# A change to a kernel

A Trainium2 kernel in raw Bass for eight cores. Each change is traced through the code before it is run; then its result is given, and at the end why.

## The inputs

From the reference program:

~~~python
D_MODEL = 1024
BATCH = 8
SEQ = 4096
DEPTH = 1
HEAD_DIM = 64
MIX_WIDTH = D_MODEL
ATTN_WIDTH = MIX_WIDTH // 2
SGU_WIDTH = MIX_WIDTH - ATTN_WIDTH
N_Q_HEADS = ATTN_WIDTH // HEAD_DIM
N_KV_HEADS = 2
Q_PER_KV = N_Q_HEADS // N_KV_HEADS
KV_WIDTH = N_KV_HEADS * HEAD_DIM
N_SGU_HEADS = 8
SGU_HEAD_DIM = SGU_WIDTH // N_SGU_HEADS
WINDOW = 128
BLOCK = 128
CHUNK = 128
NORM_EPS = 1e-5
NEG_INF = -1e30
SPLIT_SIZES = (ATTN_WIDTH, KV_WIDTH, KV_WIDTH, ATTN_WIDTH, SGU_WIDTH, SGU_WIDTH, SGU_WIDTH)
IN_WIDTH = sum(SPLIT_SIZES)
kernel_name = "hybrid_swa_sink_gmlp_parallel_heads"
def setup_inputs(seed: int = 0) -> dict:
    key = jax.random.key(seed)
    ks = jax.random.split(key, 12)
    f32 = jnp.float32
    x = jax.random.normal(ks[0], (BATCH, SEQ, D_MODEL), f32)
    norm_g = 1.0 + 0.02 * jax.random.normal(ks[1], (DEPTH, D_MODEL), f32)
    w_in = jax.random.normal(ks[2], (DEPTH, D_MODEL, IN_WIDTH), f32) * D_MODEL ** -0.5
    b_in = 0.02 * jax.random.normal(ks[3], (DEPTH, IN_WIDTH), f32)
    attn_sinks = 0.5 * jax.random.normal(ks[4], (DEPTH, N_Q_HEADS), f32)
    sgu_ln_g = 1.0 + 0.02 * jax.random.normal(ks[5], (DEPTH, SGU_WIDTH), f32)
    sgu_ln_b = 0.02 * jax.random.normal(ks[6], (DEPTH, SGU_WIDTH), f32)
    sgu_w = jax.random.normal(ks[7], (DEPTH, N_SGU_HEADS, CHUNK, CHUNK), f32) * CHUNK ** -0.5
    sgu_b = 1.0 + 0.02 * jax.random.normal(ks[8], (DEPTH, N_SGU_HEADS, CHUNK), f32)
    w_out = jax.random.normal(ks[9], (DEPTH, MIX_WIDTH, D_MODEL), f32) * MIX_WIDTH ** -0.5
    b_out = 0.02 * jax.random.normal(ks[10], (DEPTH, D_MODEL), f32)
    final_norm_g = 1.0 + 0.02 * jax.random.normal(ks[11], (D_MODEL,), f32)
    return {"x": x, "norm_g": norm_g, "w_in": w_in, "b_in": b_in,
            "attn_sinks": attn_sinks, "sgu_ln_g": sgu_ln_g, "sgu_ln_b": sgu_ln_b,
            "sgu_w": sgu_w, "sgu_b": sgu_b, "w_out": w_out, "b_out": b_out,
            "final_norm_g": final_norm_g}
~~~

## The kernel

This version passes the check below. Parts that the changes do not touch are left out, as marked.

~~~python
from contextlib import ExitStack
import numpy as np
import ml_dtypes
import concourse.bass as bass
import concourse.mybir as mybir
from concourse.bass_utils import run_bass_kernel_spmd
F32 = mybir.dt.float32
BF16 = mybir.dt.bfloat16
AF = mybir.ActivationFunctionType
ALU = mybir.AluOpType
D = 1024
T = 4096
NCORES = 8
NT = T // 128
NS = T // 512
INW = 2816
EPS = 1e-5
NCB = 22
CB_Q, CB_K, CB_V, CB_U, CB_VS, CB_ZS, CB_ZA = 0, 4, 5, 6, 10, 14, 18
FM = [0, 1, 2, 3, 4, 6, 7, 8, 9, 14, 15, 16, 17, 18, 19, 20, 21]
PA_G, PA_BIAS, PA_ID, PA_W = 0, 8, 25, 89
PB_SINK, PB_LNB, PB_LNG, PB_BV, PB_MZ, PB_MT, PB_MC, PB_W = 0, 4, 8, 12, 140, 204, 236, 300
PH_GELU, PH_SILU, PH_EXP = 0, 1, 2
PH_FUNC = (AF.Gelu, AF.Silu, AF.Exp)
LAT = 0.10
LAT_PE = 0.18
LAT_DMA = 1.6
DMA_US_PER_KB = 1.024 / 310.0
TABLE_US = 1.5
MODE_US = 0.10
ZERO = (12, 3, 3, 3)
TIE = 0.2
class Bank:
    def __init__(self, cls, size=1):
        self.cls, self.size = cls, size
        self.at = None
        self.users = []
        self.left = 0
class Op:
    __slots__ = ("alts", "deps", "alloc", "uses", "prio", "phase", "gate", "mode", "dsem", "kb", "n", "left", "outs",
                 "eng", "fn", "fin", "index", "dval", "nready", "final", "after", "port", "lat")
    def __init__(self):
        self.outs = []
        self.fin = None
        self.final = False
class Graph:
    def __init__(self):
        self.ops = []
        self.lw = {}
        self.rd = {}
    def op(self, eng, fn, reads=(), writes=(), cost=0.1, prio=0.0, alloc=(), uses=(), phase=None, gate=None, mode=None,
           dsem=None, kb=0, final=False, after=(), port=False, lat=LAT_DMA):
        o = Op()
        o.port, o.lat = port, lat
        o.alts = eng if isinstance(eng, dict) else {eng: (cost, fn)}
        deps = {}
        for k in reads:
            if k in self.lw:
                deps[id(self.lw[k])] = self.lw[k]
        for k in writes:
            if k in self.lw:
                deps[id(self.lw[k])] = self.lw[k]
            for r in self.rd.get(k, ()):
                deps[id(r)] = r
        for b in uses:
            w = b.users[0]
            deps[id(w)] = w
        o.deps = list(deps.values())
        o.after = tuple(after)
        o.alloc, o.uses = tuple(alloc), tuple(uses)
        for b in o.alloc:
            b.users.append(o)
        for b in o.uses:
            b.users.append(o)
        o.prio, o.phase, o.gate, o.mode, o.dsem, o.kb = prio, phase, gate, mode, dsem, kb
        o.n = len(self.ops)
        o.final = final
        for k in reads:
            self.rd.setdefault(k, []).append(o)
        for k in writes:
            self.lw[k] = o
            self.rd[k] = []
        self.ops.append(o)
        return o
class Scheduler:
    ENGS = ("pe", "act", "dve", "pool", "sp")
    CAPS = {"S": 4, "V": 2, "P": 4}
    PLACES = {"S": (0,), "V": (4, 6), "P": (6, 7, 5, 4)}
    def __init__(self, graph, warm, warmed):
        self.g, self.warm, self.warmed = graph, warm, warmed
    def run(self):
# ... lines 92 to 112 left out
        mode = [None]
        port = [0.0, None]
        def now_ready(o):
            t = 0.0
            for d in o.deps:
                e = d.eng
                lat = 0.0 if (e == "pe" and "pe" in o.alts) else LAT_PE if e == "pe" else LAT
                t = max(t, d.fin + lat)
            o.nready = t
            for e in o.alts:
                avail[e].append(o)
        def shares(o, e):
            return e == "pool" and o.dsem is None and o.alts[e][0] > 0.6 or e == "dve" and o.port
        def pick_banks(o):
            t, got, taken = 0.0, [], set()
# ... lines 128 to 149 left out
        while done < len(ops):
            best = None
            cp = phases[cur[0]] if cur[0] < len(phases) else 1 << 30
            for e in self.ENGS:
                eb = None
                for o in avail[e]:
# ... lines 156 to 168 left out
                    if shares(o, e):
                        est = max(est, port[0])
                    if len(o.alts) > 1:
                        mine = est + o.alts[e][0]
                        if any(max(free[x], o.nready, port[0] if shares(o, x) else 0.0) + c < mine - 1e-9 for x, (c, _) in o.alts.items() if x != e):
                            continue
                    key = (est, o.prio, o.n)
# ... lines 176 to 185 left out
            if e == "pe":
                if mode[0] != o.mode:
                    cost += MODE_US
                mode[0] = o.mode
            o.eng, o.fn = e, fn
            free[e] = est + cost
            if shares(o, e):
                if port[1] is not None and port[1].eng != e and port[1] not in o.deps:
                    o.deps.append(port[1])
                port[0], port[1] = est + cost, o
            if o.dsem is not None:
                start = max(dma_free[0], est + cost + 0.5)
                dma_free[0] = start + o.kb * DMA_US_PER_KB
                o.fin = dma_free[0] + o.lat
            else:
# ... lines 201 to 219 left out
            if o.phase is not None:
                phase_left[o.phase] -= 1
                while cur[0] < len(phases) and phase_left[phases[cur[0]]] == 0:
                    cur[0] += 1
                    if cur[0] < len(phases):
                        w = Op()
                        w.alts, w.deps, w.alloc, w.uses, w.dsem, w.phase = {}, [self.warmed], (), (), None, None
                        self.warmed = w
                        w.eng, w.fn = "act", self.warm(PH_FUNC[phases[cur[0]] % 3])
                        w.fin = free["act"] = free["act"] + TABLE_US
                        order["act"].append(w)
            done += 1
            for x in o.outs:
# ... lines 233 to 237 left out
def emit(nc, order, eng_sem):
    dcount = {}
    merged = {"pe": order["pe"], "act": order["act"], "dve": order["dve"], "pool": order["pool"], "sp": order["sp"]}
    for e, ops in merged.items():
        k = 0
        for o in ops:
            if o.dsem is not None:
                dcount[id(o.dsem)] = dcount.get(id(o.dsem), 0) + 16
                o.dval = dcount[id(o.dsem)]
            else:
                k += 1
                o.index = k
    def program(e):
        seen = {}
        items = []
        for o in merged[e]:
            need = {}
            for d in o.deps:
                if d.eng == "pe" and e == "pe":
                    continue
                sem, val = (d.dsem, d.dval) if d.dsem is not None else (eng_sem[d.eng], d.index)
                if seen.get(id(sem), 0) >= val:
                    continue
                if need.get(id(sem), (None, 0))[1] < val:
                    need[id(sem)] = (sem, val)
            for sem, val in need.values():
                seen[id(sem)] = val
            inc = (o.dsem, 16) if o.dsem is not None else (eng_sem[e], 1)
            items.append((o.fn, list(need.values()), inc))
        return items
    progs = {e: program(e) for e in merged}
    finals = {}
    for e in merged:
        for o in merged[e]:
            if o.final:
                finals[id(o.dsem)] = (o.dsem, max(o.dval, finals.get(id(o.dsem), (None, 0))[1]))
    def run(engine, items):
        for fn, waits, inc in items:
            for sem, val in waits:
                engine.wait_ge(sem, val)
            fn(engine).then_inc(inc[0], inc[1])
    def sync(e):
        run(e, progs["sp"])
        for sem, val in finals.values():
            e.wait_ge(sem, val)
    with nc.Block() as block:
        block.tensor(lambda e: run(e, progs["pe"]))
        block.scalar(lambda e: run(e, progs["act"]))
        block.vector(lambda e: run(e, progs["dve"]))
        block.gpsimd(lambda e: run(e, progs["pool"]))
        block.sync(sync)
def build_program():
    nc = bass.Bass("TRN2", target_bir_lowering=False)
    def din(name, shape, dt=F32):
        return nc.dram_tensor(name, list(shape), dt, kind="ExternalInput").ap()
# ... lines 293 to 302 left out
    out_d = nc.dram_tensor("out", [T, D], F32, kind="ExternalOutput").ap()
    with ExitStack() as es:
        def sb(name, shape, dt):
            return es.enter_context(nc.sbuf_tensor(name, list(shape), dt))
        def sem(name):
            return es.enter_context(nc.semaphore(name))
# ... lines 309 to 312 left out
        xa = sb("xa", [128, 4, D], F32)
        xe = sb("xe", [128, 4, D], F32)
        xn = sb("xn", [128, 4, D], BF16)
        xT = sb("xT", [128, 2, 8, 512], BF16)
        qT = sb("qT", [128, 2, 4, 512], BF16)
        kT = sb("kT", [128, 12, 128], BF16)
        v_r = sb("v_r", [128, 12, 128], BF16)
        zaT = sb("zaT", [128, 4, 512], BF16)
        uT = sb("uT", [128, 4, 512], BF16)
        zsT = sb("zsT", [128, 4, 512], BF16)
        vs_f = sb("vs_f", [128, 4, 512], F32)
        vln = sb("vln", [128, 4, 512], BF16)
        PT = sb("PT", [128, 2, 2, 768], BF16)
        msk = sb("msk", [128, 2, 768], BF16)
        LR = sb("LR", [128, 2, 512], F32)
        mixT = sb("mixT", [128, 2, 8, 512], BF16)
        sgt = sb("sgt", [128, 2, 512], F32)
        raw = xn[:].rearrange("p a b -> p (a b)").bitcast(F32).rearrange("p (c t) -> p c t", c=4)
        junk = sb("junk", [128, D], BF16)
        ones64 = sb("ones64", [128, 64], BF16)
        esink = sb("esink", [128, 4], F32)
        bvs = sb("bvs_sb", [128, 512], F32)
        WT = sb("WT_bf", [128, 8, 128], BF16)
        Cmat = sb("Cmat", [128, 4, 128], F32)
        pa = sb("pack_a_sb", [128, PA_W], F32)
        pb = sb("pack_b_sb", [128, PB_W], F32)
        gcol, bias_fm = pa[:, PA_G:PA_G + 8], pa[:, PA_BIAS:PA_BIAS + 17]
        ident = pa[:, PA_ID:PA_W].bitcast(BF16)
        lnb, lng = pb[:, PB_LNB:PB_LNB + 4], pb[:, PB_LNG:PB_LNG + 4]
        bv_bc = pb[:, PB_BV:PB_BV + 128]
        mz, mt, mc = (pb[:, a:b].bitcast(BF16) for a, b in ((PB_MZ, PB_MT), (PB_MT, PB_MC), (PB_MC, PB_W)))
        bout = sb("bout_sb", [128, D], F32)
        gf = sb("gf_sb", [128, D], F32)
        nh = sb("neghalf", [128, 4], F32)
        dmy = sb("dmy", [128, 2], F32)
        st_ss = sb("st_ss", [128, 2, 4], F32)
        st_ms = sb("st_ms", [128, 2, 4], F32)
        st_rs = sb("st_rs", [128, 2, 4], F32)
        st_bn = sb("st_bn", [128, 4, 6], F32)
        st_mv = sb("st_mv", [128, 4, 2], F32)
        st_ve = sb("st_ve", [128, 4], F32)
        st_lr = sb("st_lr", [128, 4], F32)
        st_fs = sb("st_fs", [128, 4], F32)
        st_fm = sb("st_fm", [128, 4], F32)
        st_fr = sb("st_fr", [128, 4], F32)
        pp = es.enter_context(nc.psum_tensor("pp", [128, 8, 512], F32))
        def bank(h):
            return pp[:, h.at, :]
        def banks(h):
            return pp[:, h.at:h.at + h.size, :]
        eng_sem = {e: sem("s_" + e) for e in ("pe", "act", "dve", "pool")}
        d_xa = [sem(f"d_xa{i}") for i in range(4)]
        d_xe = [sem(f"d_xe{i}") for i in range(4)]
        d_st = [sem(f"d_st{i}") for i in range(4)]
        d_wo = [sem(f"d_wo{i}") for i in range(8)]
        d_tr = [sem(f"d_tr{i}") for i in range(4)]
        G = Graph()
        d_once = []
        def load_const(key, dst, src, eng="act", kb=64, prio=0.0, after=()):
            s = sem(f"d_c{len(d_once)}")
            d_once.append(s)
            G.op(eng, lambda e: e.dma_start(out=dst, in_=src), writes=[key] if isinstance(key, str) else key, cost=0.5,
                 dsem=s, kb=kb, prio=prio, after=after)
        def warm(func):
            return lambda e: e.activation(out=dmy[:, 1:2], in_=dmy[:, 0:1], func=func)
        def load_xa(st, tt):
            after = [w_op[13 + 2 * tt]] if st == 1 else ()
            G.op("act" if st == 0 and tt % 2 else "sp", lambda e: e.dma_start(out=xa[:, tt, :], in_=x_d[(4 * st + tt) * 128:(4 * st + tt + 1) * 128, :]),
                 writes=[("xa", tt)], cost=0.5, dsem=d_xa[tt], kb=512, prio=st - 1.5 + 0.01 * tt if st else -9.5, after=after)
        for tt in range(4):
            load_xa(0, tt)
        load_const(["c_gcol", "c_ident", "c_biasfm"], pa[:], pa_d, eng="act", kb=48, prio=-9.6)
        G.op("dve", lambda e: e.memset(vln[:, 0, :], 0.0), writes=["warm0"], cost=0.2, prio=-9)
        G.op("pool", lambda e: e.memset(nh[:], -0.5), writes=["nh"], prio=-9)
        G.op("pool", lambda e: e.memset(dmy[:], 1.0), writes=["dmy"], prio=-9)
        G.op("pool", lambda e: e.memset(ones64[:], 1.0), writes=["ones64"], prio=-9)
        warmed = G.op("act", warm(AF.Gelu), reads=["dmy"], writes=["dmy1"], cost=1.5, prio=-9)
        mix32 = mixT[:].bitcast(F32).rearrange("p a b c -> p (a b c)")
        w_op = {}
        def load_w(cb):
            i = cb % 8
            if i < 4:
                stage, key, s = xe[:, i, :], [("xe", i, 0), ("xe", i, 1)], d_xe[i]
            else:
                stage, key, s = mix32[:, (i - 4) * D:(i - 3) * D], [("mst", i - 4)], d_st[i - 4]
            o = G.op("sp", lambda e: e.dma_start(out=stage, in_=win_d[cb]), reads=[] if cb else [("xa", 1)], writes=key, cost=0.5, dsem=s, kb=512,
                     prio=-1.4 + 0.01 * cb, after=[w_op[cb - 1]] if cb else ())
            w_op[cb] = o
            if cb in FM:
                dst = w_fm[:, FM.index(cb), :, :]
            elif cb == CB_V:
                dst = w_v[:]
            else:
                dst = w_vs[:, :, (cb - CB_VS) * 128:(cb - CB_VS + 1) * 128]
            src = stage.rearrange("p (k c) -> p k c", k=8)
            gb = gcol.unsqueeze(2).to_broadcast([128, 8, 128])
            fn = lambda e: e.tensor_tensor(out=dst, in0=src, in1=gb, op=ALU.mult)
            G.op({"dve": (1.22, fn), "pool": (2.6, fn)}, None, reads=key + ["c_gcol"], writes=[("w", cb)], prio=-1.0 + 0.01 * cb, port=True)
        def square_x(st, tt):
            par = st % 2
            G.op("act", lambda e: e.activation(out=junk[:], in_=xa[:, tt, :], func=AF.Square, accum_out=st_ss[:, par, tt:tt + 1]),
                 reads=[("xa", tt)], writes=["junk", ("ss", par, tt)], cost=1.25, prio=(st - 1.0 if st > 1 else -2.0) + 0.01 * tt + 0.05)
        def rstd_x(st, tts):
            par = st % 2
            a, b = tts[0], tts[-1] + 1
            G.op("pool", lambda e: e.tensor_scalar(out=st_ms[:, par, a:b], in0=st_ss[:, par, a:b], scalar1=1.0 / D, scalar2=EPS,
                                                   op0=ALU.mult, op1=ALU.add),
                 reads=[("ss", par, t) for t in tts], writes=[("ms", par, t) for t in tts], cost=0.19, prio=st - 1.0 if st > 1 else -2.0)
            G.op("pool", lambda e: e.tensor_tensor(out=st_rs[:, par, a:b], in0=st_ms[:, par, a:b], in1=nh[:, 0:b - a], op=ALU.pow),
                 reads=[("ms", par, t) for t in tts] + ["nh"], writes=[("rs", par, t) for t in tts], cost=0.57, prio=st - 1.0 if st > 1 else -2.0)
        def scale_x(st, tt):
            par = st % 2
            fa = lambda e: e.activation(out=xn[:, tt % 4, :], in_=xa[:, tt, :], func=AF.Copy, scale=st_rs[:, par, tt:tt + 1])
            fd = lambda e: e.tensor_scalar(out=xn[:, tt % 4, :], in0=xa[:, tt, :], scalar1=st_rs[:, par, tt:tt + 1], scalar2=None,
                                           op0=ALU.mult)
            G.op({"act": (1.16, fa), "dve": (0.75, fd)}, None, reads=[("xa", tt), ("rs", par, tt)], writes=[("xn", tt % 4)],
                 prio=(st - 0.9 if st > 1 else -2.0) + 0.01 * tt, port=True)
            if st + 1 < NS:
                load_xa(st + 1, tt)
        def xkeys(st, ts):
            return [("xT", st % 2, t) for t in ts]
        def transpose_x(st, tt):
            xb = st % 2
            if st > 1:
                G.op("sp", lambda e: e.dma_start_transpose(out=xT[:, xb, :, tt * 128:(tt + 1) * 128], in_=xn[:, tt % 4, :]),
                     reads=[("xn", tt % 4)], writes=[("xT", xb, tt)], cost=0.5, dsem=d_tr[tt], kb=400, lat=4.0, prio=st - 0.8 + 0.04 * tt)
                return
            h = Bank("P")
            hd = []
            if st == 0:
                hd = [Bank("P")]
                def zero(e):
                    for i in range(ZERO[tt]):
                        ins = e.matmul(bank(hd[0]), lhsT=vln[:, 0, 0:128], rhs=vln[:, 0, :], start=True, stop=True)
                    return ins
                G.op("pe", zero, reads=["warm0"] + ([("tr", tt - 1)] if tt else []), cost=0.43 * ZERO[tt] if tt == 0 else 0.22 * ZERO[tt],
                     alloc=hd, prio=-5, mode="full")
            def tr(e):
                pt = bank(h).bitcast(BF16).rearrange("p (c t) -> p c t", c=8)
                for c in range(8):
                    ins = e.transpose(pt[:, c, :], xn[:, tt % 4, c * 128:(c + 1) * 128], ident)
                return ins
# ... lines 455 to 457 left out
            def ps(h=h):
                return bank(h).bitcast(BF16).rearrange("p (c t) -> p c t", c=8)
            G.op({"dve": (0.68, lambda e: e.tensor_copy(out=out, in_=ps())), "act": (1.06, lambda e: e.activation(out=out, in_=ps(), func=AF.Copy))},
                 None, uses=[h], writes=[("xT", xb, tt)], prio=st - 0.79 + 0.04 * tt if st else -3)
        def fm_group(st, cb, dst, key, func, prio):
            h = Bank("P")
            xb = st % 2
            def mm(e):
                for k in range(8):
                    ins = e.matmul(bank(h), lhsT=w_fm[:, FM.index(cb), k, :], rhs=xT[:, xb, k, :], start=(k == 0), stop=(k == 7))
                return ins
            ph = None if func is None else 3 * st + (PH_GELU if func == AF.Gelu else PH_SILU)
            G.op("pe", mm, reads=xkeys(st, range(4)) + [("w", cb)], cost=1.73, alloc=[h], prio=prio, mode="full", gate=ph)
            bias = bias_fm[:, FM.index(cb):FM.index(cb) + 1]
            if func is None:
                G.op({"dve": (0.745, lambda e: e.tensor_scalar(out=dst, in0=bank(h), scalar1=bias, scalar2=None, op0=ALU.add)),
                      "act": (0.69, lambda e: e.activation(out=dst, in_=bank(h), func=AF.Identity, bias=bias))},
                     None, uses=[h], reads=["c_biasfm"], writes=[key], prio=prio)
            else:
                G.op("act", lambda e: e.activation(out=dst, in_=bank(h), func=func, bias=bias), uses=[h], reads=["c_biasfm"],
                     writes=[key], cost=0.69, prio=prio - 0.3, phase=ph)
        def qkv(st):
# ... lines 480 to 486 left out
            def mmv(e):
                for tt in range(4):
                    for k in range(8):
                        ins = e.matmul(bank(h)[:, tt * 128:(tt + 1) * 128], lhsT=xT[:, xb, k, tt * 128:(tt + 1) * 128],
                                       rhs=w_v[:, k, :], start=(k == 0), stop=(k == 7))
                return ins
            G.op("pe", mmv, reads=xkeys(st, range(4)) + [("w", CB_V)], cost=1.79, alloc=[h], prio=v0 + 0.3, mode="full")
            def vsrc(lo, a, b):
                return bank(h).rearrange("p (a c) -> p a c", a=4)[lo:lo + 64, a:b, :]
            def vop(lo, a, b, slot):
                G.op("dve", lambda e: e.tensor_tensor(out=v_r[lo:lo + 64, slot:slot + b - a, :], in0=vsrc(lo, a, b),
                                                      in1=bv_bc[lo:lo + 64].unsqueeze(1).to_broadcast([64, b - a, 128]), op=ALU.add),
                     uses=[h], reads=["c_bv"], writes=[("v", lo, slot + i) for i in range(b - a)], cost=0.15 + 0.134 * (b - a), prio=v0 + 0.3)
            vop(0, 0, 4, ks)
# ... lines 501 to 505 left out
        def vs_first(hs):
            for c in range(4):
                def mmvs(e, c=c):
                    for tt in range(4):
                        for k in range(8):
                            ins = e.matmul(bank(hs[tt])[:, c * 128:(c + 1) * 128], lhsT=xT[:, 0, k, tt * 128:(tt + 1) * 128],
                                           rhs=w_vs[:, k, c * 128:(c + 1) * 128], start=(k == 0), stop=(k == 7))
                    return ins
                G.op("pe", mmvs, reads=xkeys(0, range(4)) + [("w", CB_VS + c)],
                     writes=[("vs0", t) for t in range(4)], cost=1.8, alloc=hs if c == 0 else (),
                     uses=() if c == 0 else hs, prio=-0.38 + 0.02 * c, mode="full")
        def vs_tile(st, tt, h=None):
            xb, vb = st % 2, (4 * st + tt) % 4
            v0 = st - 0.38 + 0.02 * tt
            if h is None:
                h = Bank("P")
                def mmvs(e):
                    for k in range(8):
                        ins = e.matmul(bank(h), lhsT=xT[:, xb, k, tt * 128:(tt + 1) * 128], rhs=w_vs[:, k, :], start=(k == 0),
                                       stop=(k == 7))
                    return ins
                G.op("pe", mmvs, reads=[("xT", xb, tt)] + [("w", CB_VS + c) for c in range(4)], cost=1.73,
                     alloc=[h], prio=v0, mode="full", gate=3 * st - 1)
            G.op("dve", lambda e: e.tensor_tensor(out=vs_f[:, vb, :], in0=bank(h), in1=bvs[:], op=ALU.add), uses=[h],
                 reads=([("vs0", tt)] if st == 0 else []) + ["c_bvs"], writes=[("vs_f", vb)], cost=0.68, prio=v0 - 0.3)
            G.op("act", lambda e: e.activation(out=vs_f[:, vb, :], in_=vs_f[:, vb, :], func=AF.Gelu), writes=[("vs_f", vb)],
                 cost=0.6, prio=v0 - 0.3, phase=3 * st + PH_GELU)
            G.op("dve", lambda e: e.bn_stats(out=st_bn[:, vb, :], in_=vs_f[:, vb, :]), reads=[("vs_f", vb)], writes=[("bn", vb)],
                 cost=0.69, prio=v0)
            G.op("dve", lambda e: e.bn_aggr(out=st_mv[:, vb, :], in_=st_bn[:, vb, :]), reads=[("bn", vb)], writes=[("mv", vb)],
                 cost=0.18, prio=v0)
            G.op("pool", lambda e: e.tensor_scalar(out=st_ve[:, vb:vb + 1], in0=st_mv[:, vb, 1:2], scalar1=1.0, scalar2=EPS,
                                                   op0=ALU.mult, op1=ALU.add),
                 reads=[("mv", vb)], writes=[("ve", vb)], cost=0.19, prio=v0)
            G.op("pool", lambda e: e.tensor_tensor(out=st_lr[:, vb:vb + 1], in0=st_ve[:, vb:vb + 1], in1=nh[:, 0:1], op=ALU.pow),
                 reads=[("ve", vb), "nh"], writes=[("lr", vb)], cost=0.57, prio=v0)
            G.op("dve", lambda e: e.tensor_scalar(out=vln[:, tt, :], in0=vs_f[:, vb, :], scalar1=st_mv[:, vb, 0:1],
                                                  scalar2=st_lr[:, vb:vb + 1], op0=ALU.subtract, op1=ALU.mult),
                 reads=[("vs_f", vb), ("mv", vb), ("lr", vb)], writes=[("vln", tt)], cost=0.55, prio=v0 + 0.1, port=True)
        def gelu_part(st):
            for c in range(4):
                fm_group(st, CB_U + c, uT[:, c, :], ("uT", c), AF.Gelu, st - 0.46 + 0.02 * c)
            hs = [Bank("P") if st == 0 else None for _ in range(4)]
            if st == 0:
                vs_first(hs)
            for tt in range(4):
                vs_tile(st, tt, hs[tt])
        def silu_part(st):
            for c in range(4):
                fm_group(st, CB_ZS + c, zsT[:, c, :], ("zsT", c), AF.Silu, st - 0.22 + 0.02 * c)
            for c in range(4):
                fm_group(st, CB_ZA + c, zaT[:, c, :], ("zaT", c), AF.Silu, st - 0.14 + 0.02 * c)
        def mix_part(st):
            mb = st % 2
            for jj in range(4):
                h = Bank("P")
                def mmg(e, jj=jj, h=h):
                    for pc in range(4):
                        for hh in range(2):
                            hd = 2 * jj + hh
                            ins = e.matmul(bank(h)[hh * 64:(hh + 1) * 64, pc * 128:(pc + 1) * 128],
                                           lhsT=vln[:, pc, hd * 64:(hd + 1) * 64], rhs=WT[:, hd, :], start=True, stop=True)
                    return ins
                v0 = st - 0.12 + 0.01 * jj
                G.op("pe", mmg, reads=[("vln", pc) for pc in range(4)] + ["WT", ("Cmat", jj)], cost=0.45, alloc=[h], prio=v0 - 5, mode="col")
                sb_ = jj % 2
                G.op("pool", lambda e, jj=jj: e.tensor_tensor(out=uT[:, jj, :], in0=uT[:, jj, :], in1=zsT[:, jj, :], op=ALU.mult),
                     reads=[("uT", jj), ("zsT", jj)], writes=[("uT", jj)], cost=1.27, prio=v0)
                G.op("dve", lambda e, jj=jj, h=h, sb_=sb_: e.scalar_tensor_tensor(
                    out=sgt[:, sb_, :].rearrange("p (c t) -> p c t", c=4), in0=bank(h).rearrange("p (c t) -> p c t", c=4),
                    scalar=lng[:, jj:jj + 1], in1=Cmat[:, jj, :].unsqueeze(1).to_broadcast([128, 4, 128]), op0=ALU.mult, op1=ALU.add),
                    uses=[h], reads=["c_lng", ("Cmat", jj)], writes=[("sgt", sb_)], cost=0.745, prio=v0 - 0.5)
                fn = lambda e, jj=jj, sb_=sb_: e.tensor_tensor(out=mixT[:, mb, 4 + jj, :], in0=sgt[:, sb_, :], in1=uT[:, jj, :], op=ALU.mult)
                G.op({"dve": (0.70, fn), "pool": (1.16, fn)}, None, reads=[("sgt", sb_), ("uT", jj)],
                     writes=[("mixS", mb, jj), ("mst", 2 * mb), ("mst", 2 * mb + 1)], prio=v0, port=True)
        def attention(st, j):
            n = 4 * st + j
# ... lines 583 to 589 left out
            S = Bank("S", 4)
            def mms(e):
                sv = banks(S)
                for q0, cs in ((0, (0, 3)), (1, (3, 4))):
                    for g in range(2):
                        gs = slice(g * 64, (g + 1) * 64)
                        for r, slot in ((0, s1), (1, s0)):
                            if first and r == 1:
                                continue
                            ins = e.matmul(sv[r * 64:(r + 1) * 64, 2 * g + q0, 0:128 * (cs[1] - cs[0])], lhsT=kT[gs, slot, r * 64:(r + 1) * 64],
                                           rhs=qT[gs, qb, cs[0]:cs[1], j * 128:(j + 1) * 128], start=True, stop=True)
                for g in range(2):
                    gs = slice(g * 64, (g + 1) * 64)
                    for r, slot in ((0, s0), (1, s1)):
                        if first and r == 0:
                            continue
                        ins = e.matmul(sv[r * 64:(r + 1) * 64, 2 * g + 1, 128:384], lhsT=kT[gs, slot, r * 64:(r + 1) * 64],
                                       rhs=qT[gs, qb, :, j * 128 + r * 64:j * 128 + r * 64 + 64], start=True, stop=True)
                return ins
            G.op("pe", mms, reads=[("qT", qb, c) for c in range(4)] + [("kT", (n - 1) // 4 % 3), ("kT", n // 4 % 3)], cost=0.45, alloc=[S],
                 prio=v0 - 10, mode="quad", gate=ph)
            if first:
                G.op("dve", lambda e: e.memset(v_r[64:128, s1, :], 0.0), writes=[("v", 64, s1)], prio=-8, cost=0.2)
                G.op("dve", lambda e: e.memset(PT[64:128, p2, :, 0:512], 0.0), writes=[("PT", p2)], prio=-8, cost=0.9)
                def ex(e):
                    e.activation(out=PT[0:64, p2, :, 0:384], in_=banks(S)[0:64, 0::2, 0:384], func=AF.Exp, scale=0.125)
                    e.activation(out=PT[0:64, p2, :, 384:512], in_=banks(S)[0:64, 1::2, 0:128], func=AF.Exp, scale=0.125)
                    return e.activation(out=PT[64:128, p2, :, 512:768], in_=banks(S)[64:128, 1::2, 128:384], func=AF.Exp, scale=0.125)
                def mk(e):
                    e.tensor_tensor(out=PT[0:64, p2, :, 0:512], in0=PT[0:64, p2, :, 0:512], in1=msk[0:64, :, 0:512], op=ALU.mult)
                    return e.tensor_tensor(out=PT[64:128, p2, :, 512:768], in0=PT[64:128, p2, :, 512:768], in1=msk[64:128, :, 512:768], op=ALU.mult)
            else:
                def ex(e):
                    return e.activation(out=PT[:, p2, :, :].rearrange("p g (b c) -> p (g b) c", b=2), in_=banks(S)[:, :, 0:384], func=AF.Exp, scale=0.125)
                def mk(e):
                    return e.tensor_tensor(out=PT[:, p2, :, :], in0=PT[:, p2, :, :], in1=msk[:], op=ALU.mult)
            G.op("act", ex, uses=[S], writes=[("PT", p2)], cost=2.0 if first else 1.47, prio=v0 - 0.5, phase=ph)
            G.op("dve", mk, reads=["msk"], writes=[("PT", p2)], cost=0.96, prio=v0 - 0.5, port=True)
            V = Bank("V", 2)
            def mmpv(e):
                vb = banks(V)
                for half in range(2):
                    hs_ = slice(half * 64, half * 64 + 64)
                    for lhs, c0, st_ in ((v_r, 0, True), (None, 256, False)):
                        for g in range(2):
                            rhs = PT[:, p2, g, 0:512].rearrange("p (c q) -> p c q", c=4)[:, :, hs_]
                            lhsT = ones64[:, :] if lhs is None else v_r[:, s1, g * 64:(g + 1) * 64]
                            ins = e.matmul(vb[g * 64:(g + 1) * 64, half, c0:c0 + 256], lhsT=lhsT, rhs=rhs, start=st_,
                                           stop=first and half == 0, skip_group_check=True)
                for lhs, c0 in ((v_r, 0), (None, 256)):
                    for half, slot in ((0, s0), (1, s2)):
# ... lines 641 to 643 left out
                        for g in range(2):
                            lhsT = ones64[hr, :] if lhs is None else v_r[hr, slot, g * 64:(g + 1) * 64]
                            ins = e.matmul(vb[g * 64:(g + 1) * 64, half, c0:c0 + 256], lhsT=lhsT,
                                           rhs=PT[hr, p2, g, 512:768], start=False, stop=True, skip_group_check=True)
                return ins
            vkeys = [("v", 0, s1), ("v", 64, s2), ("v", 64, s1)] + ([] if first else [("v", 0, s0)])
# ... lines 650 to 652 left out
            def lnop(e):
                for c in range(4):
                    ins = e.activation(out=LR[:, lb, c * 128:(c + 1) * 128].rearrange("p (h q) -> p h q", h=2),
                                       in_=banks(V)[:, :, 256 + c * 64:320 + c * 64], func=AF.Ln, bias=esink[:, c:c + 1])
                return ins
            G.op("act", lnop, uses=[V], reads=["esink"], writes=[("LR", lb)], cost=1.25, prio=v0 - 0.6, phase=ph)
            G.op("act", lambda e: e.activation(out=LR[:, lb, :], in_=LR[:, lb, :], func=AF.Exp, scale=-1.0), reads=[("LR", lb)],
                 writes=[("LR", lb)], cost=0.63, prio=v0 - 0.6, phase=ph)
            if last:
                G.op("dve", lambda e: e.tensor_tensor(out=raw[:, :, j * 128:(j + 1) * 128].rearrange("p c (h q) -> p c h q", h=2),
                                                      in0=banks(V)[:, :, 0:256].rearrange("p h (c q) -> p c h q", c=4),
                                                      in1=LR[:, lb, :].rearrange("p (c h q) -> p c h q", c=4, h=2), op=ALU.mult),
                     uses=[V], reads=[("LR", lb)], writes=[("raw", j)] + [("xn", i) for i in range(4)], cost=0.69, prio=v0 - 0.6)
                return
            G.op("dve", lambda e: e.tensor_tensor(out=LR[:, lb, :].rearrange("p (c h q) -> p c h q", c=4, h=2),
                                                  in0=banks(V)[:, :, 0:256].rearrange("p h (c q) -> p c h q", c=4),
                                                  in1=LR[:, lb, :].rearrange("p (c h q) -> p c h q", c=4, h=2), op=ALU.mult),
                 uses=[V], writes=[("LR", lb)], cost=0.69, prio=v0 - 0.6)
            G.op("pool", lambda e: e.tensor_tensor(out=mixT[:, mb, 0:4, j * 128:(j + 1) * 128],
                                                   in0=LR[:, lb, :].rearrange("p (c q) -> p c q", c=4),
                                                   in1=zaT[:, :, j * 128:(j + 1) * 128], op=ALU.mult),
                 reads=[("LR", lb)] + [("zaT", c) for c in range(4)],
                 writes=[("mixA", mb, j), ("mst", 2 * mb), ("mst", 2 * mb + 1)], cost=1.15, prio=v0 - 0.5)
        def gate_last():
            mb = (NS - 1) % 2
            for c in range(4):
                fn = lambda e, c=c: e.tensor_tensor(out=mixT[:, mb, c, :], in0=raw[:, c, :], in1=zaT[:, c, :], op=ALU.mult)
                G.op({"dve": (0.70, fn), "pool": (1.16, fn)}, None, reads=[("raw", j) for j in range(4)] + [("zaT", c)],
                     writes=[("mixA", mb, j) for j in range(4)] if c == 0 else [("mixC", c)], prio=NS - 1.6 + 0.01 * c, port=True)
        def load_xe(n):
            s = n % 4
            st = n // 4
            if st == NS - 1:
                r, keys = xa, [("xa", s)]
            else:
                r, keys = xe, [("xe", s, 0), ("xe", s, 1)]
                G.op("sp", lambda e: e.dma_start(out=xe[:, s, :], in_=x_d[n * 128:(n + 1) * 128, :]), writes=keys,
                     cost=0.5, dsem=d_xe[s], kb=512, prio=st + 0.2 + 0.1 * s)
            fn = lambda e: e.tensor_tensor(out=r[:, s, :], in0=r[:, s, :], in1=bout[:], op=ALU.add)
            G.op({"pool": (2.35, fn)}, None, reads=["c_bout"], writes=keys, prio=st + 0.4 + 0.1 * s, port=True)
        def out_tile(n):
            st, tt, s = n // 4, n % 4, n % 4
            mb = st % 2
            r, rk, dst_ = (xa, "xh", d_st) if st == NS - 1 else (xe, "xe", d_xe)
            rin = [("xa", s)] if st == NS - 1 else []
            v0 = st + 1.0 + 0.12 * tt
            if st == NS - 1:
                v0 = st + 0.3 + 0.1 * tt
            for hf in range(2):
                h = Bank("P")
                def mmo(e, hf=hf, h=h):
                    for ec in range(8):
                        ins = e.matmul(bank(h), lhsT=mixT[:, mb, ec, tt * 128:(tt + 1) * 128], rhs=w_out[:, ec, hf * 512:(hf + 1) * 512],
                                       start=(ec == 0), stop=(ec == 7))
                    return ins
                G.op("pe", mmo, reads=[("mixA", mb, tt)] + ([("mixC", c) for c in (1, 2, 3)] if st == NS - 1 else []) + [("mixS", mb, jj) for jj in range(4)] + [("w_out", k) for k in range(8)],
                     cost=1.73, alloc=[h], prio=v0 + 0.05 * hf, mode="full")
                G.op("dve", lambda e, hf=hf, h=h: e.tensor_tensor(out=r[:, s, hf * 512:(hf + 1) * 512], in0=bank(h),
                                                                  in1=r[:, s, hf * 512:(hf + 1) * 512], op=ALU.add),
                     uses=[h], reads=rin, writes=[(rk, s, hf)], cost=0.68, prio=v0 - 0.5)
            G.op("act", lambda e: e.activation(out=junk[:], in_=r[:, s, :], func=AF.Square, accum_out=st_fs[:, s:s + 1]),
                 reads=[(rk, s, 0), (rk, s, 1)], writes=["junk", ("fs", s)], cost=1.25, prio=v0)
            G.op("pool", lambda e: e.tensor_scalar(out=st_fm[:, s:s + 1], in0=st_fs[:, s:s + 1], scalar1=1.0 / D, scalar2=EPS,
                                                   op0=ALU.mult, op1=ALU.add), reads=[("fs", s)], writes=[("fm", s)], cost=0.19, prio=v0)
            G.op("pool", lambda e: e.tensor_tensor(out=st_fr[:, s:s + 1], in0=st_fm[:, s:s + 1], in1=nh[:, 0:1], op=ALU.pow),
                 reads=[("fm", s), "nh"], writes=[("fr", s)], cost=0.57, prio=v0)
            G.op("dve", lambda e: e.scalar_tensor_tensor(out=r[:, s, :], in0=r[:, s, :], scalar=st_fr[:, s:s + 1], in1=gf[:],
                                                         op0=ALU.mult, op1=ALU.mult),
                 reads=[("fr", s), "c_gf"], writes=[(rk, s, 0), (rk, s, 1)], cost=1.29, prio=v0, port=True)
            G.op("sp", lambda e: e.dma_start(out=out_d[n * 128:(n + 1) * 128, :], in_=r[:, s, :]),
                 reads=[(rk, s, 0), (rk, s, 1)], cost=0.5, dsem=dst_[s], kb=512, prio=v0, final=True)
        def setup_late():
            stage_w = LR[:].rearrange("p a (h t) -> p (a h) t", t=128)
            load_const([("LR", 0), ("LR", 1)], stage_w, wT_d, eng="sp", kb=512, prio=-0.95, after=[w_op[21]])
            load_const(["c_sink", "c_lnb", "c_lng", "c_bv", "c_mask"], pb[:], pb_d, eng="pool", kb=134, prio=-8.9)
            load_const("c_bvs", bvs[:], bvs_d, eng="sp", kb=256, prio=-1.4 + 0.125)
            load_const("c_bsB", Cmat[:], bsB_d, eng="sp", kb=256, prio=-0.94, after=[w_op[21]])
            G.op("dve", lambda e: e.tensor_tensor(out=WT[:], in0=stage_w, in1=mc.unsqueeze(1).to_broadcast([128, 8, 128]), op=ALU.mult),
                 reads=[("LR", 0), ("LR", 1), "c_mask"], writes=["WT"], cost=1.2, prio=-0.3)
            G.op("act", lambda e: e.activation(out=esink[:], in_=pb[:, PB_SINK:PB_SINK + 4], func=AF.Exp), reads=["c_sink"], writes=["esink"], cost=0.25,
                 prio=0, phase=PH_EXP)
            for g in range(2):
                G.op("dve", lambda e, g=g: e.tensor_copy(out=msk[:, g, 0:512].rearrange("p (c q) -> p c q", c=4),
                                                         in_=mz.unsqueeze(1).to_broadcast([128, 4, 128])),
                     reads=["c_mask", ("w", 3)], writes=["msk"], cost=0.4, prio=-0.3, port=True)
                G.op("dve", lambda e, g=g: e.tensor_copy(out=msk[:, g, 512:768].rearrange("p (c q) -> p c q", c=4),
                                                         in_=mt.unsqueeze(1).to_broadcast([128, 4, 64])),
                     reads=["c_mask", ("w", 3)], writes=["msk"], cost=0.3, prio=-0.3, port=True)
            h = Bank("P")
            def cmat_mm(e):
                for jj in range(4):
                    for hh in range(2):
                        ins = e.matmul(bank(h)[hh * 64:(hh + 1) * 64, jj * 128:(jj + 1) * 128], lhsT=ones64[:, :], rhs=WT[:, 2 * jj + hh, :],
                                       start=True, stop=True)
                return ins
            G.op("pe", cmat_mm, reads=["ones64", "WT"], alloc=[h], cost=0.6, prio=-9, mode="col")
            def cm(e):
                for jj in range(4):
                    ins = e.scalar_tensor_tensor(out=Cmat[:, jj, :], in0=bank(h)[:, jj * 128:(jj + 1) * 128], scalar=lnb[:, jj:jj + 1],
                                                 in1=Cmat[:, jj, :], op0=ALU.mult, op1=ALU.add)
                return ins
            G.op("dve", cm, uses=[h], reads=["c_lnb"], writes=["c_bsB"] + [("Cmat", jj) for jj in range(4)], cost=1.3, prio=-0.3)
            load_const("c_bout", bout[:], bout_d, eng="sp", kb=512, prio=-0.3, after=[w_op[21]])
            load_const("c_gf", gf[:], gf_d, eng="sp", kb=512, prio=-0.3, after=[w_op[21]])
        def load_w_out():
            wout_v = wout_d.rearrange("(k p) c -> k p c", p=128)
            for k in range(8):
                G.op("pool", lambda e, k=k: e.dma_start(out=w_out[:, k, :], in_=wout_v[k]), reads=[("w", 21)], writes=[("w_out", k)],
                     dsem=d_wo[k], kb=512, cost=0.6, prio=-0.1)
        for cb in range(NCB):
            load_w(cb)
        for tt in range(4):
            square_x(0, tt)
            rstd_x(0, [tt])
# ... lines 767 to 804 left out
        _MAKESPAN, _ORDER = sched.makespan, order
# ... lines 806 to 826 left out
    def words(m):
        return np.ascontiguousarray(m.astype(ml_dtypes.bfloat16)).view(f32)
# ... lines 829 to 838 left out
_NC_CACHE = {}
# ... lines 840 to 854 left out
~~~

## The check

Each version is built for the chip and then run in the instruction-level simulator with its race detector on. The run must end, and the outputs must be finite and agree with the reference within bounds. A version can fail by a data race, a semaphore race, a deadlock, NaN or inf, wrong values, a read of memory that it has not written, or a refusal by the build. The simulator fills memory that was never written with NaN and refuses most reads of bytes that still belong to an earlier tile.

## Change 1, to the kernel above

~~~diff
--- before.py
+++ after.py
@@ -355,6 +355,7 @@
         st_fs = sb("st_fs", [128, 4], F32)
         st_fm = sb("st_fm", [128, 4], F32)
         st_fr = sb("st_fr", [128, 4], F32)
+        st_fe = sb("st_fe", [128, 4], F32)
         pp = es.enter_context(nc.psum_tensor("pp", [128, 8, 512], F32))
         def bank(h):
             return pp[:, h.at, :]
@@ -710,6 +711,29 @@
                 G.op("dve", lambda e, hf=hf, h=h: e.tensor_tensor(out=r[:, s, hf * 512:(hf + 1) * 512], in0=bank(h),
                                                                   in1=r[:, s, hf * 512:(hf + 1) * 512], op=ALU.add),
                      uses=[h], reads=rin, writes=[(rk, s, hf)], cost=0.68, prio=v0 - 0.5)
+                if n == NT - 1:
+                    G.op("act", lambda e, hf=hf: e.activation(out=junk[:, hf * 512:(hf + 1) * 512], in_=r[:, s, hf * 512:(hf + 1) * 512], func=AF.Square,
+                                                              accum_out=st_fe[:, hf:hf + 1]),
+                         reads=[(rk, s, hf)], writes=["junk" if hf == 0 else "junk1", ("fe", hf)], cost=0.8, prio=v0 - 0.7)
+                    G.op("dve", lambda e, hf=hf: e.tensor_tensor(out=xe[:, 0, hf * 512:(hf + 1) * 512], in0=r[:, s, hf * 512:(hf + 1) * 512],
+                                                                 in1=gf[:, hf * 512:(hf + 1) * 512], op=ALU.mult),
+                         reads=[(rk, s, hf), "c_gf"], writes=[("xe", 0, hf)], cost=0.66, prio=v0 - 0.2, port=True)
+            if n == NT - 1:
+                G.op("pool", lambda e: e.tensor_scalar(out=st_fe[:, 2:3], in0=st_fe[:, 0:1], scalar1=1.0 / D, scalar2=EPS,
+                                                       op0=ALU.mult, op1=ALU.add), reads=[("fe", 0)], writes=[("fe", 2)], cost=0.19, prio=v0)
+                G.op("pool", lambda e: e.scalar_tensor_tensor(out=st_fm[:, s:s + 1], in0=st_fe[:, 1:2], scalar=1.0 / D, in1=st_fe[:, 2:3],
+                                                              op0=ALU.mult, op1=ALU.add),
+                     reads=[("fe", 1), ("fe", 2)], writes=[("fm", s)], cost=0.25, prio=v0)
+                G.op("pool", lambda e: e.tensor_tensor(out=st_fr[:, s:s + 1], in0=st_fm[:, s:s + 1], in1=nh[:, 0:1], op=ALU.pow),
+                     reads=[("fm", s), "nh"], writes=[("fr", s)], cost=0.57, prio=v0)
+                G.op("act", lambda e: e.activation(out=r[:, s, 0:512], in_=xe[:, 0, 0:512], func=AF.Copy, scale=st_fr[:, s:s + 1]),
+                     reads=[("fr", s), ("xe", 0, 0)], writes=[(rk, s, 0)], cost=0.6, prio=v0)
+                G.op("dve", lambda e: e.tensor_scalar(out=r[:, s, 512:1024], in0=xe[:, 0, 512:1024], scalar1=st_fr[:, s:s + 1], scalar2=None,
+                                                      op0=ALU.mult), reads=[("fr", s), ("xe", 0, 1)], writes=[(rk, s, 1)], cost=0.4, prio=v0, port=True)
+                for hf, eng, ds in ((0, "act", d_st[s]), (1, "sp", d_xe[s])):
+                    G.op(eng, lambda e, hf=hf: e.dma_start(out=out_d[n * 128:(n + 1) * 128, hf * 512:(hf + 1) * 512], in_=r[:, s, hf * 512:(hf + 1) * 512]),
+                         reads=[(rk, s, hf)], cost=0.5, dsem=ds, kb=256, prio=v0, final=True)
+                return
             G.op("act", lambda e: e.activation(out=junk[:], in_=r[:, s, :], func=AF.Square, accum_out=st_fs[:, s:s + 1]),
                  reads=[(rk, s, 0), (rk, s, 1)], writes=["junk", ("fs", s)], cost=1.25, prio=v0)
             G.op("pool", lambda e: e.tensor_scalar(out=st_fm[:, s:s + 1], in0=st_fs[:, s:s + 1], scalar1=1.0 / D, scalar2=EPS,
~~~

### Trace

**Step 1. Hunks.**
- Hunk 1 adds `st_fe`, a [128, 4] F32 SBUF tensor of 16 bytes per partition.
- Hunk 2a, inside the `hf` loop of `out_tile` when `n == NT - 1` (31): adds an ACT half-square into `junk` and `st_fe[:, hf]`, and a DVE multiply of `r` by `gf` into `xe[:, 0, half]`.
- Hunk 2b: adds three small Pool ops on `st_fe`, `st_fm[:, 3]` and `st_fr[:, 3]`.
- Hunk 2c: adds an ACT scale of half 0 and a DVE scale of half 1, both back into `r[:, 3, :]` = `xa[:, 3, :]`.
- Hunk 2d: adds two half stores. Half 0 is on queue `act` with `d_st[3]`; half 1 is on queue `sp` with `d_xe[3]`. Then `return` skips the old square, norm, multiply and store for n = 31.

**Step 2. Values for n = 31.** st = 7 = NS-1, tt = s = 3, r = `xa`, rk = "xh" and v0 = 7.6. The mean of squares is assembled as fe2 = fe0/D + EPS, then fm = fe1/D + fe2, then pow -0.5. This equals the old formula. Column 0 is written under ("fe",0), column 1 under ("fe",1) and column 2 under ("fe",2), each before its reader. The output halves are (r·gf)·rstd, the same product up to rounding. The stores cover columns 0..511 and 512..1023 of rows 3968..4095. The arithmetic is consistent.

**Step 3. Is `xe[:, 0, :]` free?** Its last user is tile 24 (st = 6, s = 0), whose store reads ("xe",0,0) and ("xe",0,1). The new DVE op writes ("xe",0,hf), so `for r in self.rd.get(k, ())` adds that store as a dependency. `load_xe(28)` uses `xa`, so it makes no later load into this slot. The key list closes this.

**Step 4. Does "junk1" lose an order?** Half 1 writes `junk[:, 512:1024]` under a new name, while tile 30's Square writes all of `junk` under "junk". Half 0 does write "junk", so its item waits for the ACT count of tile 30's Square. Half 1 reads ("xh",3,1), which follows another 1.73 us matmul group and a DVE add, so it should be listed after half 0 and inherit that wait on ACT. By the printed costs, tile 30's Square becomes ready about 3.4 us before half 1. The greedy order is not enforced by any key, and part of the selection code is left out. This remains a small risk and not a finding.

**Step 5. Are the operands legal?** All new operands are in SBUF, so GpSimd touches no PSUM. The scale and scalar operands are [128, 1] columns. The DVE multiply has two SBUF inputs that both start at partition 0, and the Pool `scalar_tensor_tensor` takes an immediate scalar. The Trainium skill does not say whether Pool runs that form. No printed line refuses it.

**Step 6. Who counts on `d_xe[3]`?** The printed users are `load_w` with cb = 3, 11 and 19, `load_xe`, the stores of st < 7, and now the half-1 store. All are issued by "sp". `emit` walks each queue in order, so the new store takes the largest value on that semaphore. Its target follows queue order.

**Step 7. Who counts on `d_st[3]`?** In `load_w`, `i = cb % 8` and `d_st[i - 4]` give cb = 7 and cb = 15, both issued on "sp". Before the change, tile 31's store was also on "sp", giving 16, 32 and 48. Now that store is on "act". The question is what number each one receives.

**Step 8. The assignment, by hand.** `merged = {"pe": ..., "act": ..., "dve": ..., "pool": ..., "sp": ...}` is walked by `for e, ops in merged.items()`, with one `dcount` per semaphore across all engines. Values therefore follow queue-list order, then position within a queue:
- pe has no DMA.
- act has the half-0 store of tile 31: `dcount` 0 → 16, so dval = 16.
- sp, load cb 7: 16 → 32, so dval = 32.
- sp, load cb 15: 32 → 48, so dval = 48.

In time, the load of cb 7 is the first increment. `then_inc(inc[0], inc[1])` adds 16, and the semaphore stands at 16.

**Step 9. Does another mixed semaphore refute this reading?** `d_xa[1]` and `d_xa[3]` are also shared by act and sp. There the act load is the st = 0 one and is first in time as well as in the walk, so 16 on act and 32 upward on sp match. For `d_st[3]` the act user is last in time. The two cases differ exactly in that point.

**Step 10. Who waits for the wrong number?** The scale op of cb 7 reads `("mst", 3)`, whose writer is the cb 7 load. Its item becomes `wait_ge(d_st[3], 32)` on DVE or Pool. The load of cb 15 writes `("mst", 3)`, so it depends on the cb 7 load and on that scale op. On SP it also waits for 32, or for the engine count of a scale op that cannot run.

The remaining 16 can come only from the cb 15 load or from tile 31's store. The load is held behind that wait. The store reads ("xh",3,0), which rests on matmuls reading the `w_out` keys, loaded only after `("w", 21)`. Weight block 21 comes after block 15 in the `after=[w_op[cb - 1]]` chain. No other printed increment of `d_st[3]` exists, so the value stays at 16 and the cycle closes.

**Step 11. Is it a mis-met wait instead?** A wait for 32 with only 16 ever posted cannot pass early, so no stale read precedes the stall. The final wait takes `o.dval` = 16 for `d_st[3]` and would be met too early by the cb 7 load, but SP never gets there.

**Step 12. Weighing.** The deadlock depends only on the walk order of `merged` and on the cb 7 and cb 15 loads, both printed, so it holds on every schedule. It is met during weight loading, long before the last tile. The final wait with target 16 and the "junk1" name are later and weaker. The forecast is that the kernel hangs: the cb 7 scale waits for `d_st[3]` ≥ 32, while SP cannot issue the load that would raise it.

Verdict before the run: it deadlocks (chance of passing: 3 in 100).

### Result

The version was refused by the build.

~~~text
ValueError: I-6408: Engine Pool is invalid for TensorScalarPtr instruction. Must be DVE. A scalar_tensor_tensor runs only on the Vector engine (DVE), and the compiler refuses the program. Use nc.vector.scalar_tensor_tensor
  line 287, in emit: block.gpsimd(lambda e: run(e, progs["pool"]))
  line 287, in <lambda>: block.gpsimd(lambda e: run(e, progs["pool"]))
  line 278, in run: fn(engine).then_inc(inc[0], inc[1])
  line 724, in <lambda>: G.op("pool", lambda e: e.scalar_tensor_tensor(out=st_fm[:, s:s + 1], in0=st_fe[:, 1:2], scalar=1.0 / D, in1=st_fe[:, 2:3],
~~~

## Trying a fix

The message names line 724, the Pool `scalar_tensor_tensor` that writes `st_fm[:, s:s + 1]`; lines 287 and 278 are only the emit calls around it. The build takes that form on the Vector engine alone. Step 5 left this legality open. Change 1 set it off, and its other Pool ops use forms the kernel already had. A repair can put the same sum on a legal engine; `dve` keeps the early `("fe", 2)` term. The refusal came before the hang of steps 7 to 10 could show: the walk gives the ACT store 16 on `d_st[3]`, so the loads of cb 7 and 15 get 32 and 48 while the first posts 16. A semaphore of its own restores 16 and 32 and keeps the store on ACT.

~~~diff
--- before.py
+++ after.py
@@ -368,4 +368,5 @@
         d_wo = [sem(f"d_wo{i}") for i in range(8)]
         d_tr = [sem(f"d_tr{i}") for i in range(4)]
+        d_fh = sem("d_fh")
         G = Graph()
         d_once = []
@@ -722,5 +723,5 @@
                 G.op("pool", lambda e: e.tensor_scalar(out=st_fe[:, 2:3], in0=st_fe[:, 0:1], scalar1=1.0 / D, scalar2=EPS,
                                                        op0=ALU.mult, op1=ALU.add), reads=[("fe", 0)], writes=[("fe", 2)], cost=0.19, prio=v0)
-                G.op("pool", lambda e: e.scalar_tensor_tensor(out=st_fm[:, s:s + 1], in0=st_fe[:, 1:2], scalar=1.0 / D, in1=st_fe[:, 2:3],
+                G.op("dve", lambda e: e.scalar_tensor_tensor(out=st_fm[:, s:s + 1], in0=st_fe[:, 1:2], scalar=1.0 / D, in1=st_fe[:, 2:3],
                                                               op0=ALU.mult, op1=ALU.add),
                      reads=[("fe", 1), ("fe", 2)], writes=[("fm", s)], cost=0.25, prio=v0)
@@ -731,5 +732,5 @@
                 G.op("dve", lambda e: e.tensor_scalar(out=r[:, s, 512:1024], in0=xe[:, 0, 512:1024], scalar1=st_fr[:, s:s + 1], scalar2=None,
                                                       op0=ALU.mult), reads=[("fr", s), ("xe", 0, 1)], writes=[(rk, s, 1)], cost=0.4, prio=v0, port=True)
-                for hf, eng, ds in ((0, "act", d_st[s]), (1, "sp", d_xe[s])):
+                for hf, eng, ds in ((0, "act", d_fh), (1, "sp", d_xe[s])):
                     G.op(eng, lambda e, hf=hf: e.dma_start(out=out_d[n * 128:(n + 1) * 128, hf * 512:(hf + 1) * 512], in_=r[:, s, hf * 512:(hf + 1) * 512]),
                          reads=[(rk, s, hf)], cost=0.5, dsem=ds, kb=256, prio=v0, final=True)
~~~

The sum is now a Vector instruction, and its keys give it waits on ACT and Pool and give the power op a wait on DVE. `d_fh` has one increment and one final wait for 16, and `d_st[3]` again has only SP users, so the hang is closed too. One semaphore is added. The remaining risks are the unkeyed order of "junk1" behind tile 30's Square and a changed schedule; both look small. Chance of passing: 88 in 100.

The patched version passed the check.

The run confirms that the build takes the sum on DVE and that the patched version ends with correct outputs; it was not run on a chip. The patch cures the fault and keeps both half squares and both half stores, giving up only that the sum stays on Pool. `d_fh` was never tested alone, so the hang it removes is argued and not shown. The name "junk1" still leaves half 1 unordered by key behind tile 30's Square.

## Why change 1 failed

The deciding rule comes from the message: the build accepts a `scalar_tensor_tensor` on DVE only, and an immediate scalar makes no exception. Graph building only stores the lambda, so the rule is met when `fn(engine)` is called on GpSimd. Before the change, each printed `scalar_tensor_tensor` was issued on "dve", and the printed Pool statistics used `tensor_scalar` and `tensor_tensor`.

On a chip. The build refuses this version, so no program exists and nothing reaches a chip.

The trace in hindsight. Step 5 went wrong. It reached the exact call, left open "whether Pool runs that form", and closed with "No printed line refuses it", which is the absence of a rule. Every other `scalar_tensor_tensor` in the printed kernel, in `mix_part`, `cm` and `out_tile`, is on "dve", even beside Pool `tensor_scalar` statistics. That pattern does not prove the rule, but it should have kept the question open and ahead of any run-time fault.

The deadlock of steps 8 to 12 was not run, though the printed numbering supports it. Step 12 and the verdict were false in forecasting that the version hangs, since the build refuses it before any run. The patched version does not have this fault, because its half-0 store uses `d_fh`. The "junk1" name of step 4 is still there.

To carry over. When a change adds a call on an engine that has not issued that method before, settle whether the engine accepts the method before tracing semaphores: `scalar_tensor_tensor` on Pool is refused even with an immediate scalar. An unanswered legality question should stay open in the forecast.
